# A change to a kernel

A Trainium2 kernel in Tile for eight cores. Each change is traced through the code before it is run; then its result is given, and at the end why.

## The inputs

From the reference program:

~~~python
D_MODEL = 1024
BATCH = 1
SEQ = 2048
DEPTH = 1
GLA_HEADS = 4
GLA_DK = 64
GLA_DV = 128
GLA_QK_WIDTH = GLA_HEADS * GLA_DK
GLA_WIDTH = GLA_HEADS * GLA_DV
GATE_RANK = 16
GATE_NORMALIZER = 16.0
CHUNK = 64
CONV_WIDTH = D_MODEL // 2
CONV_GROUPS = 8
CONV_K = 3
MIX_WIDTH = GLA_WIDTH + CONV_WIDTH
D_FF = int(math.ceil(8 * D_MODEL / 3 / 256) * 256)
NORM_EPS = 1e-6
COL_Q = GLA_QK_WIDTH
COL_K = GLA_QK_WIDTH
COL_V = GLA_WIDTH
COL_G = GLA_WIDTH
COL_A = GATE_RANK
COL_CB = CONV_WIDTH
COL_CC = CONV_WIDTH
COL_CH = CONV_WIDTH
IN_COLS = COL_Q + COL_K + COL_V + COL_G + COL_A + COL_CB + COL_CC + COL_CH
kernel_name = "hymba_gla_shortconv_block"
_drawn_inputs = setup_float32
def setup_float32(seed: int = 0) -> dict:
    key = jax.random.key(0)
    ks = jax.random.split(key, 16)
    f32 = jnp.float32
    n = lambda k, shape, scale: (jax.random.normal(k, shape, f32) * scale)
    return {
        "x": n(ks[0], (BATCH, SEQ, D_MODEL), 1.0),
        "norm1_g": 1.0 + n(ks[1], (DEPTH, D_MODEL), 0.02),
        "w_in": n(ks[2], (DEPTH, D_MODEL, IN_COLS), D_MODEL ** -0.5),
        "w_gate_up": n(ks[3], (DEPTH, GATE_RANK, GLA_QK_WIDTH), GATE_RANK ** -0.5),
        "b_gate": n(ks[4], (DEPTH, GLA_QK_WIDTH), 0.01),
        "gla_norm_g": 1.0 + n(ks[5], (DEPTH, GLA_DV), 0.02),
        "conv_w": n(ks[6], (DEPTH, CONV_K, CONV_WIDTH), CONV_K ** -0.5),
        "w_out": n(ks[7], (DEPTH, MIX_WIDTH, D_MODEL), MIX_WIDTH ** -0.5),
        "norm2_g": 1.0 + n(ks[8], (DEPTH, D_MODEL), 0.02),
        "w_ffn_gate": n(ks[9], (DEPTH, D_MODEL, D_FF), D_MODEL ** -0.5),
        "w_ffn_up": n(ks[10], (DEPTH, D_MODEL, D_FF), D_MODEL ** -0.5),
        "w_ffn_down": n(ks[11], (DEPTH, D_FF, D_MODEL), D_FF ** -0.5),
        "norm_f_g": 1.0 + n(ks[12], (D_MODEL,), 0.02),
    }
def setup_float32(seed=0):
    import zlib
    import numpy as np
    out = dict(_drawn_inputs(seed))
    spreads = {}
    factors = {'b_gate': 8.0, 'gla_norm_g': 6.834, 'norm2_g': 4.98, 'norm_f_g': 2.887}
    for name, (base, spread) in spreads.items():
        noise = np.random.default_rng([zlib.crc32(name.encode()), seed]).standard_normal(out[name].shape)
        drawn = base * np.exp(spread * noise) if base else spread * noise
        out[name] = __import__('jax').numpy.asarray(drawn.astype(out[name].dtype))
    for name, factor in factors.items():
        out[name] = (out[name] * factor).astype(out[name].dtype)
    return out
def setup_inputs():
    return {k: jnp.asarray(v).astype(jnp.bfloat16) for k, v in setup_float32(0).items()}
~~~

## The kernel

This version passes the check below.

~~~python
import numpy as np
import concourse.bass as bass
from concourse import mybir
from concourse.libnrt import PhysicalAddress
from concourse.replica_groups import get_dma_mask_from_physical, logical_to_physical_core_id
BF = mybir.dt.bfloat16
F32 = mybir.dt.float32
ACT = mybir.ActivationFunctionType
ALU = mybir.AluOpType
ENG = mybir.EngineType
D = 1024
FF = 2816
NB = FF // 128
EPS = 1e-6
CQ, CK, CV, CG, CA, CB, CC, CH = 0, 256, 512, 1024, 1536, 1552, 2064, 2576
GROUPS = [list(range(8))]
def input_shard_spec():
    return {}
def kernel(tc, ins, outs):
    with tc.sbuf_pool(name="P", bufs=1) as P, tc.sbuf_pool(name="F", bufs=1) as F, tc.sbuf_pool(
        name="W", bufs=1
    ) as W, tc.psum_pool(name="acc", bufs=4) as PA, tc.psum_pool(name="tp", bufs=2) as PT, tc.psum_pool(
        name="oo", bufs=1
    ) as PO, tc.manual_schedule(engines={ENG.PE, ENG.DVE, ENG.Activation, ENG.Pool, ENG.SP}):
        build(tc, ins, outs, P, F, W, PA, PT, PO)
def build(tc, ins, outs, P, F, W, PA, PT, PO):
    nc = tc.nc
    V, S, G, PE = nc.vector, nc.scalar, nc.gpsimd, nc.tensor
    out = outs[0]
    x = ins["x"]
    w_in, w_out = ins["w_in"][0], ins["w_out"][0]
    w_g, w_u, w_d = ins["w_ffn_gate"][0], ins["w_ffn_up"][0], ins["w_ffn_down"][0]
    SYNC = mybir.DependencyInfo(mybir.DependencyClass.Sync, mybir.DependencyReason.DATA)
    tab = np.zeros((8, 128, 17), np.float32)
    for r in range(8):
        tab[r, :, 0:8] = (np.arange(8) < r).astype(np.float32)
        tab[r, :, 8:16] = np.where(np.arange(8) < r, 0.0, -1e30)
        tab[r, :, 16] = float(r > 0)
    table = nc.inline_tensor(tab, name="rank_table")
    xs = [P.tile([128, D], BF, name=f"x{t}") for t in range(2)]
    xh = F.tile([2, D], BF, name="xh", offset=6144)
    rk = P.tile([128, 17], F32, name="rk")
    off = 0
    def wt(shape, name, dt=BF, at=None):
        nonlocal off
        n = int(np.prod(shape[1:])) * mybir.dt.size(dt)
        o = off if at is None else at
        t = W.tile(shape, dt, name=name, offset=o)
        if at is None:
            off += (n + 63) // 64 * 64
        return t
    held_behind = []
    def load(t, in_, eng=nc.sync):
        d = eng.dma_start(out=t, in_=in_)
        for b in held_behind:
            tc.add_manual_dep(d.ins, b.ins.name, SYNC, reason="exchange_first")
    wi = w_in.rearrange("(o p) c -> p o c", p=128)
    win = {}
    for name, c0, n in [
        ("A", CA, 16), ("K", CK, 256), ("V", CV, 512), ("Q", CQ, 256),
        ("CH", CH, 512), ("CC", CC, 512), ("CB", CB, 512), ("G", CG, 512),
    ]:
        win[name] = (wt([128, 8, n], f"w{name}"), wi[:, :, c0 : c0 + n])
    def load_rows(name, lo, hi, eng=nc.sync):
        o = slice(lo, hi)
        load(win[name][0][:, o, :], win[name][1][:, o, :], eng)
    rows1 = P.tile([8, 128], BF, name="rows1")
    G.dma_start(out=rows1[:], in_=ins["norm1_g"][0].rearrange("(o p) -> o p", p=128))
    load_rows("K", 0, 2, S)
    for arm in tc.SwitchCoreId([ENG.SP]):
        r = arm.logical % 8
        for t, lo, hi in ((0, 0, 512), (0, 512, 1024), (1, 0, 1024)):
            nc.sync.dma_start(
                out=xs[t][:, lo:hi], in_=x[0, r * 256 + t * 128 : r * 256 + t * 128 + 128, lo:hi]
            )
        load_rows("K", 2, 5)
        load_rows("K", 5, 8)
        hoff = (r * 256 + 2046) % 2048
        nc.sync.dma_start(out=xh[:], in_=x[0, hoff : hoff + 2, :])
        nc.sync.dma_start(out=rk[:], in_=table[r, :, :])
    load(win["A"][0][:], win["A"][1])
    for lo, hi in ((0, 2), (2, 5), (5, 8)):
        load_rows("V", lo, hi)
    for name in ("Q", "CH", "CC"):
        load(win[name][0][:], win[name][1])
    wA, wK, wV, wQ, wCH, wCC, wCB, wG = (win[n][0] for n in ("A", "K", "V", "Q", "CH", "CC", "CB", "G"))
    rows = P.tile([23, 128], BF, name="rows")
    wup = P.tile([16, 256], BF, name="wup")
    gf = P.tile([128, D], BF, name="gf")
    ident = P.tile([128, 128], BF, name="ident")
    cmf = P.tile([128, 128], F32, name="cmf", tag="oj")
    causal = P.tile([128, 128], mybir.dt.uint16, name="causal")
    warm = P.tile([128, 128], BF, name="warm")
    one = P.tile([128, 1], F32, name="one")
    rst = P.tile([128, 2, 8], F32, name="rst")
    qz = P.tile([128, 2, 2, 256], BF, name="qz")
    pT = [P.tile([128, 4, 128], BF, name=f"pT{c}") for c in range(2)]
    V.memset(warm[:], 0.0)
    V.memset(ident[:], 0.0)
    V.memset(cmf[:], 1.0)
    V.memset(one[:], 1.0)
    oneb = P.tile([128, 1], BF, name="oneb")
    G.memset(oneb[:], 1.0)
    mhalf = P.tile([128, 4], F32, name="mhalf")
    V.memset(mhalf[:], -0.5)
    V.memset(rst[:], 1.0)
    V.memset(rst[:, 1, 0:1], 0.0)
    for t in range(2):
        V.memset(qz[:, t], 0.0)
    for c in range(2):
        V.memset(pT[c][:], 0.0)
    G.affine_select(
        out=ident[:], in_=ident[:], pattern=[[-1, 128]], compare_op=ALU.not_equal, fill=1.0, base=0, channel_multiplier=1
    )
    G.dma_start(out=rows[8:10, :], in_=ins["b_gate"][0].rearrange("(o p) -> o p", p=128))
    G.dma_start(out=wup[:], in_=ins["w_gate_up"][0])
    G.dma_start(out=rows[0:8, :], in_=ins["norm2_g"][0].rearrange("(o p) -> o p", p=128))
    G.dma_start(out=rows[10:22, :], in_=ins["conv_w"][0].rearrange("j (o p) -> (j o) p", p=128))
    G.dma_start(out=rows[22:23, :], in_=ins["gla_norm_g"][:, :])
    tiny = P.tile([128, 3], F32, name="tiny")
    S.activation(tiny[:, 0:1], warm[:, 0:1], ACT.Softplus)
    wp = PA.tile([128, 128], F32, name="acc")
    for _ in range(21):
        PE.matmul(wp[:], warm[:], warm[:], start=True, stop=True)
    njunk = [0]
    def junk_():
        njunk[0] += 1
        return P.tile([128, D], BF, name=f"junk{njunk[0]}", tag="junk")
    def rstd(r, ss, extra=EPS, ps0=0):
        n, w = ss.shape[0], ss.shape[-1]
        if extra:
            G.tensor_scalar(r, ss, extra, None, ALU.add)
            ss = r
        G.tensor_tensor(r, ss, mhalf[ps0 : ps0 + n, 0:w], ALU.pow)
    def sq_acc(src, acc, n, ps=128, ds_=slice(0, D)):
        S.activation(junk_()[0:ps, ds_], src, ACT.Square, scale=float(n) ** -0.5, accum_out=acc)
    hps = []
    def evac(dst, c0, pa, pb, g):
        cols = slice(c0, c0 + 128)
        V.tensor_tensor(dst[:, 0:5, cols], pa[:], g[:, 0:5].unsqueeze(2).to_broadcast([128, 5, 128]), ALU.mult)
        for o in range(5, 8):
            S.activation(dst[:, o, cols], pb[:, o - 5, :], ACT.Copy, scale=g[:, o : o + 1])
    def evac8(dst, src, g, c0, n, lo, nd, hi):
        if nd > lo:
            V.tensor_tensor(
                dst[:, lo:nd, c0 : c0 + n],
                src[:, lo:nd, 0:n],
                g[:, lo:nd].unsqueeze(2).to_broadcast([128, nd - lo, n]),
                ALU.mult,
            )
        for o in range(nd, hi):
            S.activation(dst[:, o, c0 : c0 + n], src[:, o, 0:n], ACT.Copy, scale=g[:, o : o + 1])
    hT = P.tile([128, 8, 258], BF, name="hT", tag="hT")
    ssn = P.tile([128, 5], F32, name="ssn")
    msn = P.tile([128, 3], F32, name="msn")
    rsn = P.tile([128, 2], F32, name="rsn")
    rso = P.tile([128, 2], F32, name="rso")
    r2 = P.tile([128, 3], F32, name="r2")
    r2b = P.tile([128, 3, 2], BF, name="r2b")
    g1 = P.tile([128, 8], F32, name="g1")
    HF = D // 2
    dj = [P.tile([128, D], BF, name=f"sqs_{t}", tag=f"h{t}") for t in range(2)]
    def ssq_a(t):
        sq_acc(xs[t][:, 0:HF], ssn[:, 2 * t : 2 * t + 1], D, 128, slice(0, HF))
    def ssq_b(t):
        V.tensor_tensor_reduce(
            dj[t][:, 0:HF], xs[t][:, HF:D], xs[t][:, HF:D], 1.0 / D, EPS, ALU.mult, ALU.add, ssn[:, 2 * t + 1 : 2 * t + 2]
        )
    for t in range(2):
        hp3 = [
            PA.tile([128, 3, 128], BF, name="acc"),
            PA.tile([128, 2, 128], BF, name="acc"),
            PT.tile([128, 3, 128], BF, name="tp"),
        ]
        for o in range(8):
            if t == 0 and o == 4:
                g1p = PT.tile([128, 8], BF, name="tp")
                PE.transpose(g1p[:], rows1[:], ident[0:8, 0:8])
            i, k = (0, o) if o < 3 else (1, o - 3) if o < 5 else (2, o - 5)
            PE.transpose(hp3[i][:, k, :], xs[t][:, o * 128 : (o + 1) * 128], ident[:])
        hps.append(hp3)
    ssq_a(0)
    ssq_b(0)
    V.tensor_copy(g1[:], g1p[:])
    for t in range(2):
        c0 = 2 + t * 128
        for i, lo, n in ((1, 3, 2), (2, 5, 3)):
            V.tensor_tensor(
                hT[:, lo : lo + n, c0 : c0 + 128],
                hps[t][i][:],
                g1[:, lo : lo + n].unsqueeze(2).to_broadcast([128, n, 128]),
                ALU.mult,
            )
        for o in range(3):
            S.activation(hT[:, o, c0 : c0 + 128], hps[t][0][:, o, :], ACT.Copy, scale=g1[:, o : o + 1])
    ssq_a(1)
    ssq_b(1)
    sst = ssn[:, 0:4].rearrange("p (t h) -> p h t", t=2)
    G.tensor_tensor(msn[:, 0:2], sst[:, 0, :], sst[:, 1, :], ALU.add)
    rstd(rsn[:], msn[:, 0:2], 0.0)
    sq_acc(xh[:], ssn[0:2, 4:5], D, 2)
    G.affine_select(
        out=cmf[:], in_=cmf[:], pattern=[[1, 128]], compare_op=ALU.is_ge, fill=0.0, base=0, channel_multiplier=-1
    )
    G.dma_start(out=gf[:], in_=ins["norm_f_g"][:].partition_broadcast(128))
    def mm_T(dst, w, c0, m, lo=2, hi=258):
        for o in range(8):
            PE.matmul(dst, w[:, o, c0 : c0 + m], hT[:, o, lo:hi], start=(o == 0), stop=(o == 7))
    def mm_tok(dst, w, t):
        for o in range(8):
            PE.matmul(dst, hT[:, o, 2 + t * 128 : 130 + t * 128], w[:, o, :], start=(o == 0), stop=(o == 7))
    kp = PA.tile([128, 2, 256], F32, name="acc")
    ap_ = PA.tile([128, 2, 16], F32, name="acc")
    atok = P.tile([128, 2, 16], BF, name="atok")
    def half(dst, w, c0, m, t):
        cols = slice(t * 128, (t + 1) * 128)
        mm_T(dst[:, cols], w, c0, m, 2 + t * 128, 130 + t * 128)
    def a_mm(t):
        mm_tok(ap_[:, t, :], wA, t)
    v = P.tile([128, 2, 512], BF, name="v")
    vps = []
    def value_mm(t, lo, hi):
        if lo == 0:
            vps.append(PA.tile([128, 512], F32, name="acc"))
        for o in range(lo, hi):
            PE.matmul(
                vps[t][:], hT[:, o, 2 + t * 128 : 130 + t * 128], wV[:, o, :], start=(o == 0), stop=(o == 7)
            )
    half(kp[:, 0, :], wK, 0, 128, 0)
    half(kp[:, 1, :], wK, 128, 128, 0)
    a_mm(0)
    half(kp[:, 0, :], wK, 0, 128, 1)
    half(kp[:, 1, :], wK, 128, 128, 1)
    a_mm(1)
    svp = PT.tile([128, 23], BF, name="tp")
    PE.transpose(svp[:], rows[:], ident[0:23, 0:23])
    hph = PT.tile([128, 8, 2], BF, name="tp")
    for o in range(8):
        PE.transpose(hph[:, o, :], xh[:, o * 128 : (o + 1) * 128], ident[0:2, 0:2])
    sv = P.tile([128, 23], F32, name="sv")
    V.tensor_copy(sv[:], svp[:])
    g2, gg = sv[:, 0:8], sv[:, 22:23]
    nbg = P.tile([128, 2], F32, name="nbg")
    V.tensor_scalar(nbg[:], sv[:, 8:10], -1.0, None, ALU.mult)
    evac8(hT, hph, g1, 0, 2, 0, 8, 8)
    V.tensor_tensor(atok[:], ap_[:], rsn[:].unsqueeze(2).to_broadcast([128, 2, 16]), ALU.mult)
    value_mm(0, 0, 2)
    atp = PT.tile([16, 2, 128], BF, name="tp")
    for t in range(2):
        PE.transpose(atp[:, t, :], atok[:, t, :], ident[:])
    aT = P.tile([16, 256], BF, name="aT")
    V.tensor_copy(aT[:].rearrange("p (t n) -> p t n", t=2), atp[:])
    value_mm(1, 0, 2)
    zp = PA.tile([128, 2, 256], F32, name="acc")
    for p in range(2):
        PE.matmul(zp[:, p, :], wup[:, p * 128 : (p + 1) * 128], aT[:], start=True, stop=True)
    value_mm(0, 2, 5)
    value_mm(1, 2, 5)
    value_mm(0, 5, 8)
    V.reciprocal(r2[:, 0:2], msn[:, 0:2])
    G.tensor_scalar(msn[0:2, 2:3], ssn[0:2, 4:5], EPS, None, ALU.add)
    G.tensor_scalar(rso[:], rsn[:], 128.0**-0.5, None, ALU.mult)
    value_mm(1, 5, 8)
    L = F.tile([128, 2, 256], F32, name="L", offset=0)
    B = F.tile([128, 2, 256], F32, name="B", offset=2048)
    Bc = F.tile([128, 2, 256], F32, name="Bc", offset=4096)
    E1 = F.tile([128, 2, 256], F32, name="E1", offset=6144)
    E2 = F.tile([128, 2, 256], F32, name="E2", offset=8192)
    for p in range(2):
        S.activation(L[:, p, :], zp[:, p, :], ACT.Softplus, bias=nbg[:, p : p + 1], scale=-1.0)
    S.activation(tiny[:, 1:2], L[:, 1, 0:1], ACT.Exp, scale=-1.0)
    snd = P.tile([128, 260], BF, name="snd")
    for p in range(2):
        V.tensor_tensor_scan(
            B[:, p, :], one[:].to_broadcast([128, 256]), L[:, p, :], 0.0, ALU.mult, ALU.add
        )
    for p in range(2):
        for c in range(2):
            s = slice(c * 128, (c + 1) * 128)
            (V if p else G).tensor_scalar(
                Bc[:, p, s], B[:, p, s], B[:, p, c * 128 + 63 : c * 128 + 64], None, ALU.subtract
            )
    V.reciprocal(r2[0:2, 2:3], msn[0:2, 2:3])
    V.tensor_copy(r2b[:, 0:2, 0], r2[:, 0:2])
    V.tensor_tensor(r2[0:2, 2:3], r2[0:2, 2:3], rk[0:2, 16:17], ALU.mult)
    V.tensor_tensor(r2b[:, 0:2, 1], r2[:, 0:2], r2b[:, 0:2, 0], ALU.subtract)
    kT = P.tile([128, 2, 256], BF, name="kT")
    for p in range(2):
        S.activation(E2[:, p, :], Bc[:, p, :], ACT.Exp, scale=1.0 / 16)
    for t in range(2):
        S.activation(v[:, t, :], vps[t][:], ACT.Copy, scale=r2[:, t : t + 1])
    V.tensor_copy(r2b[0:2, 2, 0:1], r2[0:2, 2:3])
    V.tensor_tensor(r2b[0:2, 2, 1:2], r2[0:2, 2:3], r2b[0:2, 2, 0:1], ALU.subtract)
    for p in range(2):
        V.tensor_tensor(kT[:, p, :], kp[:, p, :], E2[:, p, :], ALU.mult)
    df = P.tile([128, 4, 2], F32, name="df")
    ex = P.tile([128, 4, 2], F32, name="ex")
    et = P.tile([128, 2, 2], F32, name="et")
    V.tensor_copy(df[:, 0, :], Bc[:, :, 127])
    V.tensor_copy(df[:, 1, :], Bc[:, :, 255])
    V.tensor_copy(df[:, 2, :], B[:, :, 63])
    V.tensor_tensor(df[:, 3, :], B[:, :, 191], B[:, :, 127], ALU.subtract)
    V.tensor_copy(snd[:, 256:258], B[:, :, 255])
    V.tensor_tensor(snd[:, 258:260], B[:, :, 255], snd[:, 256:258], ALU.subtract)
    qp = PA.tile([128, 2, 256], F32, name="acc")
    mm_T(qp[:, 0, :], wQ, 0, 128)
    ktok = P.tile([128, 2, 2, 128], BF, name="ktok")
    ktp = [PT.tile([128, 2, 128], BF, name="tp") for c in range(2)]
    for p in range(2):
        for c in range(2):
            PE.transpose(ktp[c][:, p, :], kT[:, p, c * 128 : (c + 1) * 128], ident[:])
    S.copy(ktok[:, 0, :, :], ktp[0][:])
    V.tensor_copy(ktok[:, 1, :, :], ktp[1][:])
    S.activation(ex[:], df[:], ACT.Exp, scale=-1.0 / 16)
    V.tensor_tensor(et[:, 0, :], ex[:, 0, :], ex[:, 2, :], ALU.mult)
    V.tensor_tensor(et[:, 1, :], ex[:, 1, :], ex[:, 3, :], ALU.mult)
    V.tensor_copy(causal[:], cmf[:])
    chs, us = [], []
    def conv_h(ct):
        hp_ = PA.tile([128, 258], F32, name="acc")
        mm_T(hp_[:], wCH, ct * 128, 128, 0, 258)
        t = P.tile([128, 258], BF, name=f"chs{ct}")
        S.copy(t[:], hp_[:])
        chs.append(t)
    def conv_r(ct):
        G.tensor_tensor(chs[ct][:], chs[ct][:], R2[:], ALU.mult)
    rp = PA.tile([128, 258], F32, name="acc")
    for c0, n, t in ((0, 2, 2), (2, 128, 0), (130, 128, 1)):
        for i in range(2):
            PE.matmul(
                rp[:, c0 : c0 + n],
                r2b[0:n, t, i : i + 1].to_broadcast([n, 128]),
                ident[0:n, 0:n],
                start=(i == 0),
                stop=(i == 1),
            )
    KV = P.tile([128, 2, 2, 128], F32, name="KV")
    for c in range(2):
        tp_ = PA.tile([128, 2, 256], F32, name="acc")
        for p in range(2):
            PE.matmul(tp_[:, p, :], ktok[:, c, p, :], v[:, c, p * 256 : (p + 1) * 256], start=True, stop=True)
        for hh in range(2):
            s = slice(hh * 64, hh * 64 + 64)
            src = tp_[s, :, hh * 128 : hh * 128 + 128]
            if c == 0:
                for p in range(2):
                    S.activation(KV[s, c, p, :], src[:, p, :], ACT.Copy, scale=ex[s, c, p : p + 1])
            else:
                V.tensor_tensor(
                    KV[s, c, :, :], src, ex[s, c, :].unsqueeze(2).to_broadcast([64, 2, 128]), ALU.mult
                )
    S.activation(E1[:], Bc[:], ACT.Exp, scale=-1.0 / 16)
    R2 = P.tile([128, 258], F32, name="R2")
    mm_T(qp[:, 1, :], wQ, 128, 128)
    conv_h(0)
    for p in range(2):
        V.scalar_tensor_tensor(
            snd[:, p * 128 : (p + 1) * 128], KV[:, 0, p, :], et[:, 1, p : p + 1], KV[:, 1, p, :], ALU.mult, ALU.add
        )
    V.tensor_copy(R2[:], rp[:])
    rcv = P.tile([128, 8, 260], BF, name="rcv")
    with tc.collective(replica_groups=GROUPS, shared_outs=[rcv[:]], sems=1) as cc:
        (rs,) = cc.sems
        inc = cc.remote_dma_broadcast_einops(rcv[:], snd[:], remote_sem=rs, repeat="R p f -> S p R f")
        cc.wait_inc(rs, inc, acquire=[rcv[:]])
        held_behind.append(cc.last_trigger)
    for name in ("CB", "G"):
        for hf in range(2):
            load_rows(name, 4 * hf, 4 * hf + 4)
    wO = wt([128, 8, D], "wO")
    wo_v = w_out.rearrange("(o p) c -> p o c", p=128)
    for o in range(0, 8, 2):
        load(wO[:, o : o + 2, :], wo_v[:, o : o + 2, :])
    FC = [(0, 512), (512, 512), (1024, 512), (1536, 512), (2048, 512), (2560, 256)]
    wg_v = w_g.rearrange("(o p) c -> p o c", p=128)
    wu_v = w_u.rearrange("(o p) c -> p o c", p=128)
    g_start = off
    wGs, wUs = [], []
    def load_gu(i, at=None):
        c0, n = FC[i]
        a = wt([128, 8, n], f"wg{i}", at=at)
        load(a[:], wg_v[:, :, c0 : c0 + n])
        b = wt([128, 8, n], f"wu{i}", at=None if at is None else at + n * 16)
        load(b[:], wu_v[:, :, c0 : c0 + n])
        wGs.append(a)
        wUs.append(b)
    for i in range(4):
        load_gu(i)
    held_behind.clear()
    mT = P.tile([128, 8, 256], BF, name="mT")
    ys = {}
    def conv_c(ct):
        cp_ = PA.tile([128, 258], F32, name="acc")
        mm_T(cp_[:], wCC, ct * 128, 128, 0, 258)
        u = P.tile([128, 258], BF, name=f"u{ct}")
        V.tensor_tensor(u[:], cp_[:], chs[ct][:], ALU.mult)
        us.append(u)
    def cw(j, ct):
        return sv[:, 10 + j * 4 + ct : 11 + j * 4 + ct]
    def tap0(ct):
        ys[ct] = P.tile([128, 256], F32, name=f"yy{ct}", tag=f"yy{ct % 3}")
        S.activation(ys[ct][:], us[ct][:, 0:256], ACT.Copy, scale=cw(0, ct))
    yb = {}
    def tap1(ct):
        V.scalar_tensor_tensor(ys[ct][:], us[ct][:, 1:257], cw(1, ct), ys[ct][:], ALU.mult, ALU.add)
    def tap2(ct):
        yb[ct] = P.tile([128, 256], BF, name=f"y{ct}")
        V.scalar_tensor_tensor(yb[ct][:], us[ct][:, 2:258], cw(2, ct), ys[ct][:], ALU.mult, ALU.add)
    def conv_b(ct):
        bp_ = PA.tile([128, 256], F32, name="acc")
        mm_T(bp_[:], wCB, ct * 128, 128)
        V.tensor_tensor(mT[:, 4 + ct, :], bp_[:], yb[ct][:], ALU.mult)
    for p in range(2):
        for hh in range(2):
            s = slice(hh * 64, hh * 64 + 64)
            V.scalar_tensor_tensor(qz[s, p, hh, :], qp[s, p, :], 0.125, E1[s, p, :], ALU.mult, ALU.mult)
    conv_r(0)
    for ct in range(1, 3):
        conv_h(ct)
        conv_r(ct)
    tb = P.tile([128, 2, 8], F32, name="tb")
    cs = P.tile([128, 2, 8], F32, name="cs")
    wj = P.tile([128, 2, 8], F32, name="wj")
    ST = P.tile([128, 2, 128], F32, name="ST")
    Sc = P.tile([128, 2, 2, 128], BF, name="Sc")
    S1 = P.tile([128, 2, 128], F32, name="S1")
    wS = F.tile([128, 7, 128], F32, name="wS", offset=0)
    def prefix():
        V.tensor_tensor(
            tb[:],
            rcv[:, :, 256:258].rearrange("p j c -> p c j"),
            rcv[:, :, 258:260].rearrange("p j c -> p c j"),
            ALU.add,
        )
        V.tensor_tensor(tb[:], tb[:], rk[:, 0:8].unsqueeze(1).to_broadcast([128, 2, 8]), ALU.mult)
        V.tensor_tensor_scan(
            cs[:].rearrange("p a b -> p (a b)"),
            rst[:].rearrange("p a b -> p (a b)"),
            tb[:].rearrange("p a b -> p (a b)"),
            0.0,
            ALU.mult,
            ALU.add,
        )
        for p in range(2):
            V.scalar_tensor_tensor(tb[:, p, :], cs[:, p, :], cs[:, p, 7:8], rk[:, 8:16], ALU.subtract, ALU.add)
        S.activation(wj[:], tb[:], ACT.Exp, scale=1.0 / 16)
        S.activation(tiny[:, 2:3], wj[:, 0, 0:1], ACT.Silu)
        G.tensor_tensor(wS[:], rcv[:, 0:7, 128:256], wj[:, 1, 0:7].unsqueeze(2).to_broadcast([128, 7, 128]), ALU.mult)
        G.tensor_tensor(wS[:, 0:3, :], wS[:, 0:3, :], wS[:, 3:6, :], ALU.add)
        G.tensor_tensor(wS[:, 0, :], wS[:, 0, :], wS[:, 1, :], ALU.add)
        G.tensor_tensor(wS[:, 2, :], wS[:, 2, :], wS[:, 6, :], ALU.add)
        G.tensor_tensor(ST[:, 1, :], wS[:, 0, :], wS[:, 2, :], ALU.add)
    def cpred(c, sp):
        V.copy_predicated(
            pT[c][:], causal[:].unsqueeze(1).to_broadcast([128, 4, 128]), sp[:].rearrange("p a b c -> p (a b) c")
        )
    sps = []
    op = [PO.tile([128, 512], F32, name=f"o{c}") for c in range(2)]
    for c in range(2):
        s = slice(c * 128, (c + 1) * 128)
        sp = PA.tile([128, 2, 2, 128], F32, name="acc")
        for p in range(2):
            PE.matmul(sp[:, p, :, :], kT[:, p, s], qz[:, p, :, s], start=True, stop=True)
        sps.append(sp)
    prefix()
    conv_h(3)
    conv_r(3)
    for c in range(2):
        cpred(c, sps[c])
    conv_c(0)
    tap0(0)
    def st0(j):
        if j == 0:
            V.tensor_scalar(ST[:, 0, :], rcv[:, 0, 0:128], wj[:, 0, 0:1], None, ALU.mult)
        else:
            V.scalar_tensor_tensor(
                ST[:, 0, :], rcv[:, j, 0:128], wj[:, 0, j : j + 1], ST[:, 0, :], ALU.mult, ALU.add
            )
    def sc(p, i):
        if i == 0:
            V.scalar_tensor_tensor(S1[:, p, :], ST[:, p, :], et[:, 0, p : p + 1], KV[:, 0, p, :], ALU.mult, ALU.add)
        elif i == 1:
            V.tensor_scalar(Sc[:, 0, p, :], ST[:, p, :], ex[:, 2, p : p + 1], None, ALU.mult)
        else:
            V.tensor_scalar(Sc[:, 1, p, :], S1[:, p, :], ex[:, 3, p : p + 1], None, ALU.mult)
    for j in range(4):
        st0(j)
    conv_c(1)
    tap0(1)
    st0(4)
    tap1(0)
    st0(5)
    tap2(0)
    st0(6)
    for c in range(2):
        for hd in range(4):
            PE.matmul(
                op[c][:, hd * 128 : (hd + 1) * 128],
                pT[c][:, hd, :],
                v[:, c, hd * 128 : (hd + 1) * 128],
                start=(hd == 0),
                stop=False,
                skip_group_check=True,
            )
    conv_c(2)
    tap0(2)
    for p in range(2):
        sc(p, 0)
    for p in range(2):
        sc(p, 1)
    tap1(1)
    for p in range(2):
        sc(p, 2)
    conv_c(3)
    tap0(3)
    tap2(1)
    ss4 = P.tile([128, 2, 4], F32, name="ss4")
    r4 = P.tile([128, 2, 4], F32, name="r4")
    def inter(t):
        s = slice(t * 128, (t + 1) * 128)
        for hd in range(4):
            PE.matmul(
                op[t][:, hd * 128 : (hd + 1) * 128],
                qz[:, hd // 2, hd % 2, s],
                Sc[:, t, hd // 2, :],
                start=False,
                stop=(hd == 3),
                skip_group_check=True,
            )
        oj = P.tile([128, 128], F32, name=f"oj{t}", tag="oj")
        for hd in range(4):
            S.activation(
                oj[:],
                op[t][:, hd * 128 : (hd + 1) * 128],
                ACT.Square,
                scale=rso[:, t : t + 1],
                accum_out=ss4[:, t, hd : hd + 1],
            )
        rstd(r4[:, t, :], ss4[:, t, :])
    sg = P.tile([128, 2, 512], BF, name="sg")
    def gate(t):
        gp = PA.tile([128, 512], F32, name="acc")
        mm_tok(gp[:], wG, t)
        S.activation(sg[:, t, :], gp[:], ACT.Silu, scale=rsn[:, t : t + 1])
    def onorm(t):
        on = P.tile([128, 512], BF, name=f"on{t}")
        for hd in range(4):
            hs = slice(hd * 128, (hd + 1) * 128)
            V.scalar_tensor_tensor(on[:, hs], op[t][:, hs], r4[:, t, hd : hd + 1], sg[:, t, hs], ALU.mult, ALU.mult)
        return on
    def o_to_T(t, on):
        otp = PT.tile([128, 4, 128], BF, name="tp")
        for hd in range(4):
            PE.transpose(otp[:, hd, :], on[:, hd * 128 : (hd + 1) * 128], ident[:])
        V.tensor_scalar(mT[:, 0:4, t * 128 : (t + 1) * 128], otp[:], gg, None, ALU.mult)
    conv_b(0)
    tap1(2)
    tap2(2)
    conv_b(1)
    inter(0)
    tap1(3)
    tap2(3)
    inter(1)
    gate(0)
    conv_b(2)
    on0 = onorm(0)
    gate(1)
    o_to_T(0, on0)
    on1 = onorm(1)
    conv_b(3)
    x1 = [P.tile([128, D], F32, name=f"x1_{t}") for t in range(2)]
    h2T = P.tile([128, 8, 256], BF, name="h2T", tag="hT")
    ss2 = P.tile([128, 2, 4], F32, name="ss2")
    rs2 = P.tile([128, 2], F32, name="rs2")
    h2 = {}
    def proj(t, n, mid=None, defer=False):
        s = slice(t * 128, (t + 1) * 128)
        mp = PA.tile([128, 512], F32, name="acc")
        for o in range(8):
            PE.matmul(mp[:], mT[:, o, s], wO[:, o, n * 512 : (n + 1) * 512], start=(o == 0), stop=(o == 7))
            if o == 3 and mid:
                mid()
        for q, (lo, hi) in enumerate([(0, 512)] if n == 0 else [(0, 256), (256, 512)]):
            ds_ = slice(n * 512 + lo, n * 512 + hi)
            V.scalar_tensor_tensor(
                x1[t][:, ds_], mp[:, lo:hi], rsn[:, t : t + 1], xs[t][:, ds_], ALU.mult, ALU.add
            )
            if not defer:
                sq_acc(x1[t][:, ds_], ss2[:, t, n + q : n + q + 1], D, 128, ds_)
        if n == 0 and not defer:
            proj_eps(t)
    def proj_eps(t):
        G.tensor_scalar(ss2[:, t, 3:4], ss2[:, t, 0:1], EPS, None, ALU.add)
    def norm2_a(t):
        G.tensor_tensor(ss2[:, t, 3:4], ss2[:, t, 3:4], ss2[:, t, 1:2], ALU.add)
        G.tensor_tensor(ss2[:, t, 3:4], ss2[:, t, 3:4], ss2[:, t, 2:3], ALU.add)
        rstd(rs2[:, t : t + 1], ss2[:, t, 3:4], 0.0)
        hh = P.tile([128, D], BF, name=f"h2_{t}", tag=f"h{t}")
        V.tensor_scalar(hh[:, 0:640], x1[t][:, 0:640], rs2[:, t : t + 1], None, ALU.mult)
        S.activation(hh[:, 640:1024], x1[t][:, 640:1024], ACT.Copy, scale=rs2[:, t : t + 1])
        h2[t] = hh
    def norm2_b(t):
        pa = PT.tile([128, 5, 128], BF, name="tp")
        pb = PT.tile([128, 3, 128], BF, name="tp")
        for o in range(8):
            PE.transpose(pa[:, o, :] if o < 5 else pb[:, o - 5, :], h2[t][:, o * 128 : (o + 1) * 128], ident[:])
        evac(h2T, t * 128, pa, pb, g2)
    fT = F.tile([128, NB, 256], BF, name="fT", offset=0)
    nu = [0]
    def unit(f, t0, n):
        ci, c0 = f // 4, (f % 4) * 128
        gu = PA.tile([128, 2, n], F32, name="acc")
        for k, w in enumerate((wGs[ci], wUs[ci])):
            for o in range(8):
                PE.matmul(
                    gu[:, k, :], w[:, o, c0 : c0 + 128], h2T[:, o, t0 : t0 + n], start=(o == 0), stop=(o == 7)
                )
        sgt = P.tile([128, n], BF, name=f"sgt{nu[0]}", tag=f"sgt{nu[0] % 3}")
        nu[0] += 1
        S.activation(sgt[:], gu[:, 0, :], ACT.Silu)
        V.tensor_tensor(fT[:, f, t0 : t0 + n], gu[:, 1, :], sgt[:], ALU.mult)
    proj(0, 0)
    o_to_T(1, on1)
    proj(0, 1)
    norm2_a(0)
    proj(1, 0, defer=True)
    def mid1():
        norm2_b(0)
        sq_acc(x1[1][:, 0:512], ss2[:, 1, 0:1], D, 128, slice(0, 512))
        proj_eps(1)
    proj(1, 1, mid=mid1)
    NS = 6
    unit(0, 0, 128)
    norm2_a(1)
    unit(1, 0, 128)
    unit(2, 0, 128)
    unit(3, 0, 128)
    norm2_b(1)
    unit(4, 0, 128)
    unit(5, 0, 128)
    load_gu(4, 0)
    load_gu(5, 16384)
    wd_v = w_d.rearrange("(o p) c -> p o c", p=128)
    wDs = []
    def load_d(a, b, at):
        t = wt([128, b - a, D], f"wD{a}", at=at)
        load(t[:], wd_v[:, a:b, :])
        wDs.extend((t, i) for i in range(b - a))
    load_d(0, 6, 24576)
    load_d(6, 12, 36864)
    for f in range(NS):
        unit(f, 128, 128)
    for f in range(NS, NB):
        unit(f, 0, 256)
    S.activation(tiny[:, 0:1], one[:], ACT.Sqrt)
    load_d(12, 20, g_start)
    load_d(20, 22, g_start + 16384)
    ev = [wt([128, 8, D], f"every{t}", at=g_start + 32768 + t * 16384) for t in range(2)]
    ov = out[0].rearrange("(r t p) d -> t p r d", r=8, t=2)
    with tc.collective(
        replica_groups=GROUPS, shared_outs=[ev[0][:], ev[1][:]], sems=6, alternate_barrier_sems=True
    ) as cc:
        def deliver(k, t, ps, fo):
            for arm in tc.SwitchCoreId([ENG.Pool, ENG.SP]):
                r = arm.logical % 8
                me = arm.pa.phys
                if r:
                    dst = logical_to_physical_core_id(arm.logical - r, arm.node_id_4)
                    to = PhysicalAddress.from_phys(dst, node_id=arm.node_id_4)
                    cc.remote_dma(
                        ev[t][ps, r, :],
                        fo[ps, :],
                        remote_sem=cc.sems[2 * k + r // 4],
                        pid=to.pnc,
                        routing_id=to.rid,
                        dma_engine_mask=get_dma_mask_from_physical(me, dst),
                    )
                else:
                    cc.wait_entry_barrier(synchronizes=[ev[t][ps]])
                    nc.sync.dma_start(out=ov[t][ps, 0, :], in_=fo[ps, :])
                    for g, rs in enumerate((range(1, 4), range(4, 8))):
                        total = 0
                        for q in rs:
                            peer = logical_to_physical_core_id(arm.logical + q, arm.node_id_4)
                            total += get_dma_mask_from_physical(peer, me).bit_count()
                        sl = slice(rs[0], rs[-1] + 1)
                        cc.wait_inc(cc.sems[2 * k + g], total, acquire=[ev[t][ps, sl, :]])
                        nc.sync.dma_start(out=ov[t][ps, sl, :], in_=ev[t][ps, sl, :])
        yT = P.tile([128, 8, 128], BF, name="yT")
        pieces = [(48, 128, 128), (0, 48, 48)]
        xo = [wt([128, D], "xo", F32, at=0), x1[1]]
        xg = [wt([128, D], f"xg{b}", F32, at=4096 + 4096 * b) for b in range(2)]
        fo1 = [wt([128, D], f"fo_1{b}", at=12288 + 2048 * b) for b in range(2)]
        G.memset(yT[:, :, 0:48], 0.0)
        xhl = wt([128, 2, 256], "xhl", at=16384)
        sqT = wt([128, 2, 128], "sqT", at=16384 + 1024)
        G.tensor_copy(xhl[:, 0, :], x1[1][:, 768:1024])
        G.tensor_tensor(xhl[:, 1, :], x1[1][:, 768:1024], xhl[:, 0, :], ALU.subtract)
        G.memset(sqT[:, :, 0:48], 0.0)
        parts = [(0, 2), (2, 4), (4, 6), (6, 7), (7, 8)]
        LAST, TL = len(parts) - 1, 3
        st = {}
        def down_mm(b, i, mid=None, at=0):
            if i == 0:
                st[b] = dict(
                    ss=P.tile([128, 7], F32, name=f"ssl{b}"),
                    rf=P.tile([128, 1], F32, name=f"rfl{b}"),
                    sp=None,
                )
            lo, hi = parts[i]
            c0, c1, _ = pieces[b]
            acc = PA.tile([128, hi - lo, c1 - c0], F32, name="acc")
            for o in range(lo, hi):
                for f in range(NB):
                    PE.matmul(
                        acc[:, o - lo, :],
                        wDs[f][0][:, wDs[f][1], o * 128 : (o + 1) * 128],
                        fT[:, f, 128 + c0 : 128 + c1],
                        start=(f == 0),
                        stop=(f == NB - 1 and i < TL),
                    )
                    if mid and o == lo and f == at:
                        mid()
                if i >= TL:
                    for k in range(2):
                        PE.matmul(
                            acc[:, 0, :],
                            xhl[:, k, (o - 6) * 128 : (o - 5) * 128],
                            ident[:, c0:c1],
                            start=False,
                            stop=(k == 1),
                        )
            if i >= TL:
                V.tensor_copy(yT[:, lo, c0:c1], acc[:, 0, :])
                S.activation(sqT[:, i - TL, c0:c1], acc[:, 0, :], ACT.Square, scale=1.0 / 32)
            else:
                V.tensor_copy(yT[:, lo:hi, c0:c1], acc[:])
        def down_tok(b, i):
            lo, hi = parts[i]
            top = pieces[b][2]
            ps = slice(0, top)
            ss = st[b]["ss"]
            if i >= TL:
                if i == TL:
                    st[b]["sp"] = PA.tile([128, 1], F32, name="acc")
                sp = st[b]["sp"]
                PE.matmul(sp[:], sqT[:, i - TL, :], oneb[:], start=(i == TL), stop=(i == LAST))
            tpb = PT.tile([128, hi - lo, 128], BF, name="tp")
            for o in range(lo, hi):
                PE.transpose(tpb[:, o - lo, :], yT[:, o, :], ident[:])
            ds_ = slice(lo * 128, hi * 128)
            if i < TL:
                xv = xo[b][ps, ds_]
                x3 = xv.rearrange("p (o d) -> p o d", d=128)
                V.tensor_tensor(x3, tpb[ps], x1[1][ps, ds_].rearrange("p (o d) -> p o d", d=128), ALU.add)
                S.activation(junk_()[ps, ds_], xv, ACT.Square, scale=1.0 / 32, accum_out=ss[ps, i : i + 1])
                G.tensor_tensor(xg[b][ps, ds_], xv, gf[ps, ds_], ALU.mult)
                if i == 0:
                    G.tensor_scalar(ss[ps, 5:6], ss[ps, 0:1], EPS, None, ALU.add)
                else:
                    G.tensor_tensor(ss[ps, 5:6], ss[ps, 5:6], ss[ps, i : i + 1], ALU.add)
            else:
                if i == LAST:
                    S.activation(ss[ps, 6:7], sp[ps, :], ACT.Sqrt, bias=ss[ps, 5:6])
                V.tensor_tensor(xg[b][ps, ds_], tpb[ps, 0, :], gf[ps, ds_], ALU.mult)
            if i == LAST:
                rf = st[b]["rf"]
                V.reciprocal(rf[ps, :], ss[ps, 6:7])
                V.tensor_scalar(fo1[b][ps, 0:640], xg[b][ps, 0:640], rf[ps, :], None, ALU.mult)
                S.activation(fo1[b][ps, 640:1024], xg[b][ps, 640:1024], ACT.Copy, scale=rf[ps, :])
        ssf = P.tile([128, 3], F32, name="ssf")
        fo = P.tile([128, D], BF, name="fo_0", tag="h0")
        for n in range(2):
            ns = slice(n * 512, (n + 1) * 512)
            dp = PA.tile([128, 512], F32, name="acc")
            for f in range(NB):
                PE.matmul(
                    dp[:], fT[:, f, 0:128], wDs[f][0][:, wDs[f][1], ns], start=(f == 0), stop=(f == NB - 1)
                )
            V.tensor_tensor(x1[0][:, ns], dp[:], x1[0][:, ns], ALU.add)
            sq_acc(x1[0][:, ns], ssf[:, n : n + 1], D, 128, ns)
        V.tensor_scalar(ssf[:, 2:3], ssf[:, 0:1], ssf[:, 1:2], EPS, ALU.add, ALU.add)
        rstd(ssf[:, 0:1], ssf[:, 2:3], 0.0)
        for n in range(2):
            ns = slice(n * 512, (n + 1) * 512)
            V.scalar_tensor_tensor(fo[:, ns], x1[0][:, ns], ssf[:, 0:1], gf[:, ns], ALU.mult, ALU.mult)
        down_mm(0, 0)
        deliver(0, 0, slice(0, 128), fo)
        steps = [(b, i) for b in range(2) for i in range(LAST + 1)]
        for prev, cur in zip(steps, steps[1:]):
            tok = lambda: down_tok(*prev)
            down_mm(*cur, mid=tok, at=14 if cur[1] == LAST else 20)
            if prev == (0, LAST):
                deliver(1, 1, slice(48, 128), fo1[0])
        down_tok(1, LAST)
        deliver(2, 1, slice(0, 48), fo1[1])
~~~

## The check

Each version is built for the chip and then run in the instruction-level simulator with its race detector on. The run must end, and the outputs must be finite and agree with the reference within bounds. A version can fail by a data race, a semaphore race, a deadlock, NaN or inf, wrong values, a read of memory that it has not written, or a refusal by the build. The simulator fills memory that was never written with NaN and refuses most reads of bytes that still belong to an earlier tile. Tile gives a tile its slot at its first write; tiles of one tag take their slots in the order in which the code first writes them, while other ready work may be reordered; a deadlock over slots is found when the kernel is built. The race detector takes semaphore waits and drains, with what follows from them, as order. Queue order serves between TensorE's matmuls and transposes, except in the row-tile case below; on another engine it does not order a compute instruction's write after an earlier compute instruction's read, whatever the distance. It also counts as data races, when nothing orders them, two engines on one PSUM bank and 32-partition quadrant, reads included; two matmuls from different row tiles of one tiling mode into one bank and quadrant; and two Pool instructions in which different Q7 cores both read or both write the same 16 partitions, the cores being counted from each operand's start partition. A wait on an engine's compute instruction covers its earlier compute instructions. Most reads of SBUF or PSUM bytes last written under another tensor's name are refused, padding included.

## Change 1, to the kernel above

~~~diff
--- before.py
+++ after.py
@@ -692,23 +692,24 @@
         xg = [wt([128, D], f"xg{b}", F32, at=4096 + 4096 * b) for b in range(2)]
         fo1 = [wt([128, D], f"fo_1{b}", at=12288 + 2048 * b) for b in range(2)]
         G.memset(yT[:, :, 0:48], 0.0)
-        xhl = wt([128, 2, 256], "xhl", at=16384)
-        sqT = wt([128, 2, 128], "sqT", at=16384 + 1024)
-        G.tensor_copy(xhl[:, 0, :], x1[1][:, 768:1024])
-        G.tensor_tensor(xhl[:, 1, :], x1[1][:, 768:1024], xhl[:, 0, :], ALU.subtract)
-        G.memset(sqT[:, :, 0:48], 0.0)
+        xhl = wt([128, 2, 512], "xhl", at=16384)
+        sqT = wt([128, 4, 128], "sqT", at=16384 + 2048)
+        G.tensor_copy(xhl[:, 0, :], x1[1][:, 512:1024])
+        G.tensor_tensor(xhl[:, 1, :], x1[1][:, 512:1024], xhl[:, 0, :], ALU.subtract)
+        G.memset(sqT[:], 0.0)
         parts = [(0, 2), (2, 4), (4, 6), (6, 7), (7, 8)]
-        LAST, TL = len(parts) - 1, 3
+        LAST = len(parts) - 1
+        TL = [3, 2]
         st = {}
-        def down_mm(b, i, mid=None, at=0):
+        def down_mm(b, i, mids={}):
             if i == 0:
                 st[b] = dict(
                     ss=P.tile([128, 7], F32, name=f"ssl{b}"),
                     rf=P.tile([128, 1], F32, name=f"rfl{b}"),
-                    sp=None,
                 )
             lo, hi = parts[i]
             c0, c1, _ = pieces[b]
+            late = i >= TL[b]
             acc = PA.tile([128, hi - lo, c1 - c0], F32, name="acc")
             for o in range(lo, hi):
                 for f in range(NB):
@@ -717,57 +718,65 @@
                         wDs[f][0][:, wDs[f][1], o * 128 : (o + 1) * 128],
                         fT[:, f, 128 + c0 : 128 + c1],
                         start=(f == 0),
-                        stop=(f == NB - 1 and i < TL),
+                        stop=(f == NB - 1 and not late),
                     )
-                    if mid and o == lo and f == at:
-                        mid()
-                if i >= TL:
+                    n = (o - lo) * NB + f
+                    if n in mids:
+                        mids[n]()
+                if late:
                     for k in range(2):
                         PE.matmul(
-                            acc[:, 0, :],
-                            xhl[:, k, (o - 6) * 128 : (o - 5) * 128],
+                            acc[:, o - lo, :],
+                            xhl[:, k, (o - 4) * 128 : (o - 3) * 128],
                             ident[:, c0:c1],
                             start=False,
                             stop=(k == 1),
                         )
-            if i >= TL:
-                V.tensor_copy(yT[:, lo, c0:c1], acc[:, 0, :])
-                S.activation(sqT[:, i - TL, c0:c1], acc[:, 0, :], ACT.Square, scale=1.0 / 32)
+            if "end" in mids:
+                mids["end"]()
+            if late:
+                S.activation(sqT[:, lo - 4 : hi - 4, c0:c1], acc[:], ACT.Square, scale=1.0 / 32)
+                V.tensor_copy(yT[:, lo:hi, c0:c1], acc[:])
             else:
-                V.tensor_copy(yT[:, lo:hi, c0:c1], acc[:])
-        def down_tok(b, i):
+                (V.tensor_copy if b else S.copy)(yT[:, lo:hi, c0:c1], acc[:])
+        def down_pe(b, i):
             lo, hi = parts[i]
-            top = pieces[b][2]
-            ps = slice(0, top)
-            ss = st[b]["ss"]
-            if i >= TL:
-                if i == TL:
+            if i >= TL[b]:
+                if i == TL[b]:
                     st[b]["sp"] = PA.tile([128, 1], F32, name="acc")
-                sp = st[b]["sp"]
-                PE.matmul(sp[:], sqT[:, i - TL, :], oneb[:], start=(i == TL), stop=(i == LAST))
-            tpb = PT.tile([128, hi - lo, 128], BF, name="tp")
+                for o in range(lo, hi):
+                    PE.matmul(
+                        st[b]["sp"][:], sqT[:, o - 4, :], oneb[:], start=(o == parts[TL[b]][0]), stop=(o == 7)
+                    )
+            st[b][i] = PT.tile([128, hi - lo, 128], BF, name="tp")
             for o in range(lo, hi):
-                PE.transpose(tpb[:, o - lo, :], yT[:, o, :], ident[:])
+                PE.transpose(st[b][i][:, o - lo, :], yT[:, o, :], ident[:])
+        def down_post(b, i):
+            lo, hi = parts[i]
+            ps = slice(0, pieces[b][2])
+            ss, rf, tpb = st[b]["ss"], st[b]["rf"], st[b][i]
             ds_ = slice(lo * 128, hi * 128)
-            if i < TL:
+            three = lambda a: a[ps, ds_].rearrange("p (o d) -> p o d", d=128)
+            if i < TL[b]:
                 xv = xo[b][ps, ds_]
-                x3 = xv.rearrange("p (o d) -> p o d", d=128)
-                V.tensor_tensor(x3, tpb[ps], x1[1][ps, ds_].rearrange("p (o d) -> p o d", d=128), ALU.add)
+                V.tensor_tensor(three(xo[b]), tpb[ps], three(x1[1]), ALU.add)
                 S.activation(junk_()[ps, ds_], xv, ACT.Square, scale=1.0 / 32, accum_out=ss[ps, i : i + 1])
                 G.tensor_tensor(xg[b][ps, ds_], xv, gf[ps, ds_], ALU.mult)
                 if i == 0:
                     G.tensor_scalar(ss[ps, 5:6], ss[ps, 0:1], EPS, None, ALU.add)
                 else:
                     G.tensor_tensor(ss[ps, 5:6], ss[ps, 5:6], ss[ps, i : i + 1], ALU.add)
-            else:
-                if i == LAST:
-                    S.activation(ss[ps, 6:7], sp[ps, :], ACT.Sqrt, bias=ss[ps, 5:6])
-                V.tensor_tensor(xg[b][ps, ds_], tpb[ps, 0, :], gf[ps, ds_], ALU.mult)
+                return
             if i == LAST:
-                rf = st[b]["rf"]
+                S.activation(ss[ps, 6:7], st[b]["sp"][ps, :], ACT.Sqrt, bias=ss[ps, 5:6])
+            V.tensor_tensor(three(xg[b]), tpb[ps], three(gf), ALU.mult)
+            if i == LAST:
                 V.reciprocal(rf[ps, :], ss[ps, 6:7])
                 V.tensor_scalar(fo1[b][ps, 0:640], xg[b][ps, 0:640], rf[ps, :], None, ALU.mult)
                 S.activation(fo1[b][ps, 640:1024], xg[b][ps, 640:1024], ACT.Copy, scale=rf[ps, :])
+        def down_tok(b, i):
+            down_pe(b, i)
+            down_post(b, i)
         ssf = P.tile([128, 3], F32, name="ssf")
         fo = P.tile([128, D], BF, name="fo_0", tag="h0")
         for n in range(2):
@@ -786,11 +795,16 @@
             V.scalar_tensor_tensor(fo[:, ns], x1[0][:, ns], ssf[:, 0:1], gf[:, ns], ALU.mult, ALU.mult)
         down_mm(0, 0)
         deliver(0, 0, slice(0, 128), fo)
-        steps = [(b, i) for b in range(2) for i in range(LAST + 1)]
-        for prev, cur in zip(steps, steps[1:]):
-            tok = lambda: down_tok(*prev)
-            down_mm(*cur, mid=tok, at=14 if cur[1] == LAST else 20)
-            if prev == (0, LAST):
-                deliver(1, 1, slice(48, 128), fo1[0])
+        for i in range(1, LAST):
+            down_mm(0, i)
+            down_tok(0, i - 1)
+        down_mm(0, LAST, {18: lambda: down_tok(0, LAST - 1)})
+        down_mm(1, 0, {20: lambda: down_tok(0, LAST)})
+        deliver(1, 1, slice(48, 128), fo1[0])
+        down_mm(1, 1, {34: lambda: down_tok(1, 0)})
+        down_mm(1, 2, {22: lambda: down_tok(1, 1)})
+        down_mm(1, 3)
+        down_mm(1, 4, {4: lambda: down_tok(1, 2), "end": lambda: down_pe(1, 3)})
+        down_post(1, 3)
         down_tok(1, LAST)
         deliver(2, 1, slice(0, 48), fo1[1])
~~~

### Trace

1. The hunks in order.
 - `xhl` grows to [128,2,512] at 16384, and `sqT` to [128,4,128] at 18432. Both hold columns 512:1024 instead of 768:1024, and the memset now covers all of `sqT`.
 - `TL` becomes a list, [3, 2], and `sp=None` goes from the dict.
 - `down_mm` takes a dict `mids` keyed by matmul count `n` or "end". `late` is per piece, and late parts may hold two column blocks.
 - Evacuation: late parts run the ScalarE Square first, then the VectorE copy. Early parts use `S.copy` for b=0.
 - `down_tok` splits into `down_pe` (tags "acc" for `sp`, "tp" for `st[b][i]`) and `down_post`.
 - The driver loop is written out by hand.

2. Space at the fixed W offsets. `xhl` takes 2·512·2 = 2048 bytes, 16384..18432, and `sqT` takes 4·128·2 = 1024, 18432..19456. Below, `fo1` ends at 12288+4096 = 16384. The earlier owner is `wg5`, 8·256·2 = 4096 bytes, 16384..20480, whose last reader is `unit(21,...)`, issued before. `wD0` starts at 24576. The pool's old top is not raised, and the writes depend on the release of `wg5` only, as the smaller tiles did.

3. Is every byte of the two tiles written under its own name before a read? `G.tensor_copy(xhl[:, 0, :], x1[1][:, 512:1024])` fills 512, the subtract fills the other 512, and `G.memset(sqT[:], 0.0)` fills all of `sqT`. Columns 512:768 of `x1[1]` come from `proj(1,1)`, long before. All Pool operands start at partition 0, so core k keeps partitions 16k..16k+15 in each. No unwritten byte remains.

4. Indices of the residual matmul, `xhl[:, k, (o - 4) * 128 : (o - 3) * 128]`: o=4 gives 0:128 (x columns 512:640), o=7 gives 384:512. The product is `xhl.T @ ident[:, c0:c1]`, the transposed residual for tokens c0..c1, which fits `acc[:, o - lo, :]`. All operands are bf16 in SBUF, and the output is fp32 PSUM.

5. Does the two-block late part (b=1, i=2, o=4,5) lose a sum when o=5 starts? The block `if late:` sits inside the o loop, so block 0 runs f=0 (start), 1..21, then k=0,1 (stop) before block 1's start. That start clears the bits of the bank, not its data, as the Trainium skill's PSUM page says, and block 0 is never accumulated again. The order in the o loop makes this harmless.

6. Are all the `mids` keys met? A two-block part counts n = 0..43, a one-block part 0..21. Keys: (0,4) 18; (1,0) 20; (1,1) 34; (1,2) 22, after the first matmul of block 1; (1,4) 4 and "end". All are hit once. Tails executed: (0,0),(0,1),(0,2) in the loop, (0,3),(0,4) as mids, then (1,0),(1,1),(1,2), (1,3) split in two, and (1,4). Ten of ten.

7. The sum of squares. For b=0, `ss[5:6]` gathers i=0,1,2 with EPS, and `sp` gathers o=6,7, with start at `parts[3][0]` = 6. For b=1, i=0,1 plus `sp` over o=4 (start),5,6,7 (stop). No column is counted twice or dropped. The Square's scale 1/32 squared gives 1/1024. For b=0, `sqT[:, 2:4, 0:48]` is zero and `sqT[:, 2:4, 48:128]` is written by Square. For b=1, columns 0:48 of all four are written, and 48:128 stay finite and land in rows outside `ps`.

8. Could the `sp` group be disturbed by the matmuls between its parts? `sp` is its own "acc" tile in its own bank. Between o=5 and o=6 PE runs the rest of `down_mm(1,4)` and transposes into other banks. A start clears only its own bank, so the partial sum survives.

9. Slots of "acc", four. First writes run (1,1), (1,2), (1,3), (1,4), sp1. The fifth wants the slot of (1,1), evacuated by VectorE ahead of `down_mm(1,2)`. For b=0: (0,4), sp0, (1,0), (1,1); sp0 is released by the Sqrt in the tail at n=20 of (1,0), and the next to reuse it, (1,3), is later. "tp", two slots: (1,2), (1,3), (1,4); the third reuses that of (1,2), whose VectorE read is issued in `down_post(1,2)` first. Every wait points to an earlier instruction, so no cycle forms.

10. Does the "end" call read too early? `down_pe(1, 3)` reads `sqT[:, 2]` and `yT[:, 6]`, written by the evacuation at the end of `down_mm(1, 3)`. It stands before the evacuation of (1,4), which writes index 3 and block 7, disjoint. `down_tok(1, LAST)` reads those afterwards.

11. Engines on one bank. `S.activation(sqT..., acc[:])` and `V.tensor_copy(yT..., acc[:])` read the same bank. Tile tracks access by bank and serializes two engines within a tensor, so the swap of order costs only time. `S.copy` is alone on its bank.

12. Is `yT` safe between pieces now that ScalarE writes b=0 and VectorE b=1? The b=1 write of blocks lo:hi in columns 0:48 follows b=0's transposes of those blocks, which read all 128 columns. All are the same named tile, so Tile places the waits. Part (1,0) writes blocks 0,1 while tail (0,4) reads block 7.

13. Operands in `down_post`. `three(gf)` and `three(xg[b])` are [ps, blocks, 128], with one PSUM input `tpb[ps]`; both SBUF operands start at partition 0. For b=1, `xg[1]` columns 0:512 come from Pool (i=0,1) and 512:1024 from VectorE (i=2,3,4), complete before the final scaling. `x1[1]` rows 0:48 are overwritten in place only for i=0,1, columns 0:512, and `xhl` read only 512:1024. In b=0 part 2 the reads of `x1[1]` at 512:768 meet no later writer.

14. Collective. `deliver(0,...)` still follows `down_mm(0, 0)`, `deliver(1,...)` still follows `down_mm(1, 0)` with the tail of (0,4) inside it, and the third is last. Semaphores and counts are untouched, and `fo1[0]` is complete before its delivery.

15. No fault was found. The riskiest new access is the two-block late part of b=1 with `sp` held open over four matmuls. It is closed by the residual block inside the o loop and by `start=(o == parts[TL[b]][0]), stop=(o == 7)`. The forecast is that the version passes.

Verdict before the run: it passes the check (chance of passing: 90 in 100).

### Result

The version passed the check.

## Why change 1 passed

A near version read memory that it had not written, or went out of bounds:

~~~text
concourse.bass_interp.WorkerFailure: Worker process crashed during simulation: 2 (exit code 1), 4 (exit code 1), 6 (exit code 1)
Worker 2 raised RuntimeError: Attempt to read data for sbuf tensor sqT_5024 (id: 165) accessed memory that's potentially conflicting with
- wg5_4557 (line 48, id: 128)
(The other workers' errors are in this exception's `raised`, and on stderr.)
~~~

From that version to this one:

~~~diff
--- before.py
+++ after.py
@@ -697,5 +697,5 @@
         G.tensor_copy(xhl[:, 0, :], x1[1][:, 512:1024])
         G.tensor_tensor(xhl[:, 1, :], x1[1][:, 512:1024], xhl[:, 0, :], ALU.subtract)
-        G.memset(sqT[:, :, 0:48], 0.0)
+        G.memset(sqT[:], 0.0)
         parts = [(0, 2), (2, 4), (4, 6), (6, 7), (7, 8)]
         LAST = len(parts) - 1
~~~

The weakest place is the bytes of `sqT` that no Square fills. With `TL = [3, 2]`, piece 0 squares only o=6,7, into indices 2,3, columns 48:128. Piece 1 squares o=4..7 into all four indices, columns 0:48. Columns 48:128 of indices 0,1 therefore get no Square from either piece. `down_pe` still passes the whole `sqT[:, o - 4, :]` to the matmul for o=4,5 in piece 1. `G.memset(sqT[:], 0.0)` writes those columns under the name `sqT`.

The near version differs only in `G.memset(sqT[:, :, 0:48], 0.0)`. Its message reports a read for `sqT` that conflicts with `wg5`, which held bytes 16384..20480, while `sqT` lies at 18432..19456. The message names no instruction, but only that matmul, with o=4 or o=5, reads columns of `sqT` that the near version leaves unwritten. The rule, from the check's text and the message, is that most reads of bytes last written under another tensor's name are refused, this matmul's read of `sqT` included.

The old kernel's narrow memset sufficed because one shared `TL` of 3 let piece 0 fill columns 48:128 of both its indices. On a chip (not run) the stale columns would reach only output rows 48 and up, outside `ps`.

The trace in hindsight. The forecast was right. Step 3 decided it: "`G.memset(sqT[:], 0.0)` fills all of `sqT`"; step 7 adds the coverage by Square for each piece. Neither of these steps is false. The question that opens step 12 is loose: for b=0 ScalarE copies only the early parts, and VectorE copies blocks 6 and 7. Step 7's "48:128 stay finite" holds for two different reasons: indices 2,3 keep piece 0's squares, while indices 0,1 keep the memset's zeros alone, which the step leaves unsaid. Step 15 ranked the two-block late part of b=1, with `sp` held open, as riskiest; the near version does break on that part's reads of `sqT`, but what closes it is the memset, which step 15 does not name. The pass shows, for this build and the simulator only, that the slots of step 9 do not deadlock and that the bank sharing of step 11 is not reported as a race.

To carry over. When a per-piece threshold makes one piece use tile indices that another piece skips, list for each index which columns every piece writes, and check that an initialising write covers the rest of any full-width matmul read.
